# A change to a kernel

A Trainium2 kernel in raw Bass. Each change is traced through the code before it is run; then its result is given, and at the end why.

## The inputs

From the reference program:

~~~python
D_MODEL = 1024
BATCH = 1
SEQ = 2048
DEPTH = 1
MEM_LEN = 256
GLA_HEADS = 4
GLA_DK = D_MODEL // 16
GLA_DV = D_MODEL // 8
GLA_KW = GLA_HEADS * GLA_DK
GLA_WIDTH = GLA_HEADS * GLA_DV
GLA_GATE_RANK = 16
GLA_TAU = 16.0
GLA_CHUNK = 64
CONV_CH = D_MODEL // 4
CONV_WIDTH = 3
XA_HEADS = 4
XA_DH = D_MODEL // 16
XA_WIDTH = XA_HEADS * XA_DH
MIX_WIDTH = GLA_WIDTH + CONV_CH + XA_WIDTH
IN_SIZES = (GLA_KW, GLA_KW, GLA_WIDTH, GLA_WIDTH, GLA_GATE_RANK,
            CONV_CH, CONV_CH, CONV_CH, XA_WIDTH)
IN_COLS = sum(IN_SIZES)
D_FF = 4 * D_MODEL
LN_EPS = 1e-5
RMS_EPS = 1e-6
kernel_name = "hybrid_gla_shortconv_memxattn_deepnorm"
_drawn_inputs = setup_inputs
def setup_inputs(seed: int = 0) -> dict:
    key = jax.random.key(seed)
    ks = jax.random.split(key, 20)
    f32 = jnp.float32
    beta = (8.0 * DEPTH) ** -0.25
    def nrm(k, shape, scale):
        return jax.random.normal(k, shape, f32) * scale
    L = DEPTH
    return {
        "x": jax.random.normal(ks[0], (BATCH, SEQ, D_MODEL), f32),
        "mem": jax.random.normal(ks[1], (BATCH, MEM_LEN, D_MODEL), f32),
        "w_in": nrm(ks[2], (L, D_MODEL, IN_COLS), D_MODEL ** -0.5),
        "w_gate_up": nrm(ks[3], (L, GLA_GATE_RANK, GLA_KW), GLA_GATE_RANK ** -0.5),
        "b_gate": nrm(ks[4], (L, GLA_KW), 0.1),
        "conv_w": nrm(ks[5], (L, CONV_WIDTH, CONV_CH), CONV_WIDTH ** -0.5),
        "gla_norm_g": 1.0 + nrm(ks[6], (L, GLA_DV), 0.02),
        "w_mem_kv": nrm(ks[7], (L, D_MODEL, 2 * XA_WIDTH), D_MODEL ** -0.5),
        "w_out": nrm(ks[8], (L, MIX_WIDTH, D_MODEL), beta * MIX_WIDTH ** -0.5),
        "ln1_g": 1.0 + nrm(ks[9], (L, D_MODEL), 0.02),
        "ln1_b": nrm(ks[10], (L, D_MODEL), 0.02),
        "w_ff1": nrm(ks[11], (L, D_MODEL, D_FF), D_MODEL ** -0.5),
        "w_ff2": nrm(ks[12], (L, D_FF, D_MODEL), beta * D_FF ** -0.5),
        "ln2_g": 1.0 + nrm(ks[13], (L, D_MODEL), 0.02),
        "ln2_b": nrm(ks[14], (L, D_MODEL), 0.02),
    }
def setup_inputs(seed=0):
    import zlib
    import numpy as np
    out = dict(_drawn_inputs(seed))
    spreads = {}
    factors = {'b_gate': 6.1,
     'gla_norm_g': 22.899,
     'ln1_g': 2.734,
     'ln1_b': 2.766,
     'ln2_g': 7.522,
     'ln2_b': 7.883,
     'mem': 3.957,
     'w_mem_kv': 3.886}
    for name, (base, spread) in spreads.items():
        noise = np.random.default_rng([zlib.crc32(name.encode()), seed]).standard_normal(out[name].shape)
        drawn = base * np.exp(spread * noise) if base else spread * noise
        out[name] = __import__('jax').numpy.asarray(drawn.astype(out[name].dtype))
    for name, factor in factors.items():
        out[name] = (out[name] * factor).astype(out[name].dtype)
    return out
~~~

## The kernel

This version passes the check below. Parts that the changes do not touch are left out, as marked.

~~~python
from contextlib import ExitStack
import concourse.bass as bass
from concourse import mybir
F32 = mybir.dt.float32
F32R = mybir.dt.float32r
U8 = mybir.dt.uint8
ALU = mybir.AluOpType
ACT = mybir.ActivationFunctionType
AX_X = mybir.AxisListType.X
P = 128
BLK = 512
CH = 128
# ... lines 13 to 21 left out
J_OUT_A, J_XQ, J_Q, J_OUT_B, J_K, J_C0, J_H0, J_V = 0, 4, 6, 8, 12, 14, 15, 16
J_B0, J_G0, J_G1, J_C1, J_H1, J_B1, J_G2, J_G3 = range(20, 28)
GATE_TILE = [J_G0, J_G1, J_G2, J_G3]
# ... lines 25 to 40 left out
def hybrid_layer(nc, x, mem, w_in, w_gate_up, b_gate, conv_w, gla_norm_g, w_mem_kv, w_out,
                 ln1_g, ln1_b, w_ff1, w_ff2, ln2_g, ln2_b, normed, out):
    S, D = x.shape[1], x.shape[2]
    KT = D // P
    NBLK = S // BLK
# ... lines 46 to 61 left out
    SLOT_COL = {J_Q: 0, J_Q + 1: 128, J_K: 256, J_K + 1: 384, J_XQ: COL_XQ, J_XQ + 1: COL_XQ + 128,
                J_C0: COL_C, J_H0: COL_H, J_B0: COL_B, J_C1: COL_C + 128, J_H1: COL_H + 128, J_B1: COL_B + 128,
                J_G0: COL_G, J_G1: COL_G + 128, J_G2: COL_G + 256, J_G3: COL_G + 384}
    def slot_source(j):
        for half, j0 in ((0, J_OUT_A), (1, J_OUT_B)):
# ... lines 67 to 72 left out
    with ExitStack() as ctx:
# ... lines 74 to 86 left out
        ff = Shared()
        ff.g1_col = sb("g1_col", [P, KT])
        ff.b1_col = sb("b1_col", [P, KT])
        ff.stats = sb("f_stats", [P, NT, 2, 6])
        ff.mvar = sb("f_mvar", [P, NT, 2])
        ff.rstd = sb("f_rstd", [P, NT])
        ff.nmean = sb("f_nmean", [P, NT])
# ... lines 94 to 102 left out
            ff.relu = shared_sb("relu", [P, 2, 512])
# ... lines 104 to 179 left out
        ff.fm = [sc[0], sc[1], ob, aux]
        ff.fo = main
        ff.n_landed = [[sem(f"n_landed{hf}_{c}") for c in range(NT)] for hf in range(2)]
        ff.fm_done, ff.col_landed = sem("fm_done"), sem("col_landed")
        ff.fm_free = [sem(f"fm_free{i}") for i in range(4)]
        ff.row_landed, ff.init_step, ff.init_done = sem("row_landed"), sem("init_step"), sem("init_done")
        ff.x_hi_ready, ff.x_lo_ready = sem("x_hi_ready"), sem("x_lo_ready")
        ff.sem, ff.raw, ff.w_hi, ff.w_lo, ff.ident, ff.eps_ln = sem, raw, w_hi, w_lo, ident, eps_ln
        ff.raw_landed, ff.hi_done, ff.lo_done = raw_landed, hi_done, lo_done
        ff.main_free, ff.main_done, ff.stored = main_free, main_done, stored
        ff.first_slot = 28 * NBLK + 4
# ... lines 191 to 197 left out
        def slot_n(t, j):
            if isinstance(t, int) and t == 0 and j < 8:
                return j
            return 28 * t - 4 + j
        def turn(t, j):
            if isinstance(t, int) and t == 0 and j < 8:
                return j // 4
            return 7 * t - 1 + j // 4
        def raw_turn(t, j):
            if isinstance(t, int) and t == 0 and j < 8:
                return j // RAW
            return (4 // RAW) * (7 * t - 1) + j // RAW
        def following(t, j):
            if isinstance(t, int) and t == 0 and j < 8:
# ... lines 212 to 224 left out
        def _(sp):
            def load(t, j, source):
                if not (isinstance(t, int) and slot_n(t, j) < RAW):
# ... lines 228 to 240 left out
            for i in range(4):
                load(NBLK, i, slot_source(J_OUT_A + i))
# ... lines 243 to 252 left out
        def _(pool):
# ... lines 254 to 306 left out
            def decayed_high(t, hp):
                if isinstance(t, int) and t == 0 and hp == 0:
# ... lines 309 to 367 left out
        def _(pe):
# ... lines 369 to 406 left out
            def output_piece(t, j0, i, c):
                if j0 == J_OUT_A and c == 0:
# ... lines 409 to 486 left out
            def mixer_block(t, with_out):
# ... lines 488 to 490 left out
                for j in range(4):
                    x_transposes(j)
                    if with_out:
                        for c in range(4):
                            output_piece(t, J_OUT_A, j, c)
# ... lines 496 to 511 left out
                if with_out:
# ... lines 513 to 518 left out
                for j in range(4):
                    xattn_score(t, j)
                    for piece in parts[j][0]:
                        piece()
                    xattn_transpose(t, j)
                    for piece in parts[j][1]:
                        piece()
                    xattn_attend(t, j)
                for j in (J_K + 1, J_C0, J_H0) if with_out else (J_H0,):
# ... lines 528 to 552 left out
                    score(t, 1, c)
                    if c == 0:
                        transpose_k(t, 1)
                    quarters(3)
                    attend(t, 1, c)
                quarters(1)
                mean_square(t, 1, 0)
                quarters(1)
                mean_square(t, 1, 1)
                assert done == 32
            pe.wait_ge(const_done, 1)
            for m in range(2):
                pe.wait_ge(mem_landed[m], 16)
                transposes(m, 2 + m)
            pe.wait_ge(sc_free[0], 2)
            pe.wait_ge(sc_free[1], 2)
            for i in range(2):
                pe.wait_ge(lo_done, i + 1)
                for k in range(KT):
                    hi = w_hi[:, i, P * k:P * k + P]
                    lo = w_lo[:, i, P * k:P * k + P]
                    ins = three(main[i][:, 0:M], hi, lo, xT_hi[:, k, 0:M], xT_lo[:, k, 0:M], k == 0, k == KT - 1)
                ins.then_inc(main_done, 1)
            for i in range(2):
                pe.wait_ge(lo_done, 3 + i)
                for m in range(2):
                    for k in range(4):
                        tok = slice(P * m, P * m + P)
                        ins = three(main[2 + m][:, 0:256], xT_hi[:, 4 * i + k, tok], xT_lo[:, 4 * i + k, tok],
                                    w_hi[:, 2 + i, 256 * k:256 * k + 256], w_lo[:, 2 + i, 256 * k:256 * k + 256],
                                    i == 0 and k == 0, i == 1 and k == 3)
                    if i == 1:
                        ins.then_inc(main_done, 1)
            pe.wait_ge(const_done, 2)
            pe.wait_ge(low_split, 1)
            mixer_block(0, False)
            with pe.Fori(1, NBLK) as t:
                mixer_block(t, True)
            pe.wait_ge(sc_free[0], SC_USES * NBLK + 2)
            pe.wait_ge(sc_free[1], SC_USES * NBLK + 2)
            pe.wait_ge(ob_free, OB_USES * NBLK)
            pe.wait_ge(aux_free, AUX_USES * NBLK)
            for piece in range(32):
                half, i, c = piece // 16, piece // 4 % 4, piece % 4
# ... lines 597 to 604 stand in the diff
                    eng.wait_ge(main_done, j - 3 if j < 6 else 4)
                elif j >= 12:
                    eng.wait_ge(main_done, slot_n(0, j - 8) + 1)
                return
            p = j - 4
            group = {0: 0, 8: 1, 16: 2}.get(p - p % 4)
            if isinstance(t, int) and t == NBLK and p >= 4:
                group = 1
            if p < 0 or group is None or p % 4 == 3:
                eng.wait_ge(main_done, slot_n(t, p) + 1)
            else:
                eng.wait_ge(row_used, 9 * t - 6 + 3 * group + p % 4 + 1)
        @block.scalar
        def _(act):
            def split(t, j):
                act.wait_ge(raw_landed[j % RAW], 16 * (raw_turn(t, j) + 1))
                reuse(act, t, j)
                act.activation(w_hi[:, j % RING, :], raw[:, j % RAW, :], ACT.Copy).then_inc(hi_done, 1)
            def next_split(t, j):
                split(*following(t, j))
            def tile_done(t, j):
                act.wait_ge(main_done, slot_n(t, j) + 1)
            def xT_part(n, uses, b, j):
                act.wait_ge(sc_done[b], uses + 1)
                act.activation(xT_hi[:, 4 * b:4 * b + 4, P * j:P * j + P],
                               sc[b][:, :].rearrange("p (k n) -> p k n", k=4), ACT.Copy).then_inc(xt_hi_done, 1)
            def gate_in(t, i):
                if i < 2 and isinstance(t, int) and t == 0:
                    act.wait_ge(const_done, 3)
                    return
                if i in (2, 5):
                    j = J_H0 if i == 2 else J_H1
                    act.wait_ge(main_free[j % 4], turn(t, j) + 1)
                else:
                    act.wait_ge(yraw_ready, 6 * t + {0: -1, 1: 0, 3: 2, 4: 3}[i])
            def y_part(t, i):
                if i < 2:
                    if not (isinstance(t, int) and t == 0):
                        tile_done(t, J_OUT_B + 3)
                    src = xy_raw[:, i, :]
                    act.wait_ge(xy_copied, 4 * t + 4)
                    act.wait_ge(ob_free, OB_USES * t + OB_XA + 4)
                else:
                    act.wait_ge(yraw_ready, 6 * t + i - 2 + 1)
# ... lines 649 to 680 left out
                if c == 0:
                    act.wait_ge(yraw_ready, 6 * t + 3 * hp)
                act.activation(oT[:, :, CH * c:CH * c + CH], ob[:, 0:2 * CH].rearrange("p (e n) -> p e n", e=2),
                               ACT.Copy).then_inc(ob_free, 1)
            def square(t, hp):
                act.wait_ge(on_ready, 4 * t + 2 * hp)
                act.wait_ge(ob_free, OB_USES * t + OB_GLA + 4 * hp + 4)
                for e in range(2):
                    act.activation(rr[:, e, :], oT[:, e, :], ACT.Square).then_inc(sq_ready, 1)
            def inverse_rms(t, hp, e):
                use = AUX_USES * t + AUX_GLA + AUX_PAIR * hp + 5 + e
                act.wait_ge(aux_done, use + 1)
                act.activation(rr[:, e, :], aux[:, :], ACT.Ln, scale=1.0 / DV, bias=eps_rms[:, :]).then_inc(aux_free, 1)
                act.wait_ge(aux_free, use + 1)
                act.activation(rr[:, e, :], rr[:, e, :], ACT.Exp, scale=-0.5).then_inc(rms_ready, 1)
            def sigmoid(t, g, steps):
                tile_done(t, GATE_TILE[g])
                use = (1, 2, 4, 5)[g]
                gate_in(t, use)
                buf = gin[:, use % 2, :]
                steps.mark(act.activation(buf, main[GATE_TILE[g] % 4][:, :], ACT.Exp, scale=-1.0))
                steps.settle()
                steps.mark(act.activation(buf, buf, ACT.Ln, bias=ones[:, 0:1]))
                steps.settle()
                act.activation(buf, buf, ACT.Exp, scale=-1.0).then_inc(gin_ready, 1)
            def conv_c(t, ch):
                j = (J_C0, J_C1)[ch]
                tile_done(t, j)
                gate_in(t, 3 * ch)
                act.activation(gin[:, ch, :], main[j % 4][:, :], ACT.Copy).then_inc(main_free[j % 4], 1)
            def copy_tile(t, j, dst, scale=1.0):
                tile_done(t, j)
                act.activation(dst, main[j % 4][:, :], ACT.Copy, scale=scale).then_inc(main_free[j % 4], 1)
            def normalise(t, c, steps):
                act.wait_ge(ln_stats, 4 * (t - 1) + c + 1)
                steps.mark(act.activation(rstd[:, c:c + 1], mvar[:, c, 1:2], ACT.Ln, bias=eps_ln[:, :]))
                steps.settle()
                steps.mark(act.activation(rstd[:, c:c + 1], rstd[:, c:c + 1], ACT.Exp, scale=-0.5))
                steps.settle()
                steps.mark(act.activation(nmean[:, c:c + 1], nmean[:, c:c + 1], ACT.Copy, scale=rstd[:, c:c + 1]))
                steps.settle()
                act.activation(rows[:, c, :], rows[:, c, :], ACT.Identity, scale=rstd[:, c:c + 1],
                               bias=nmean[:, c:c + 1]).then_inc(ln_out, 1)
            def mixer_block(t, with_out, steps):
# ... lines 725 to 730 stand in the diff
                        split(0, J_Q + j - 1)
                if with_out:
                    next_split(t, J_OUT_A + 3)
                act.wait_ge(aux_done, AUX_USES * t + AUX_LOW + 1)
                act.wait_ge(y_ready, 8 * t)
                act.activation(lowT, aux[0:2 * RANK, :], ACT.Copy).then_inc(aux_free, 1)
                for i in range(2):
                    copy_tile(t, J_XQ + i, xqT[:, i, :], DK ** -0.5)
                    gate_copy(t, i, steps)
                    next_split(t, J_XQ + i)
                copy_tile(t, J_Q, qT[:, 0, :], DK ** -0.5)
                next_split(t, J_Q)
                for j in range(4):
                    act.wait_ge(xmax_ready, 4 * t + j + 1)
                    for e in range(2):
                        act.wait_ge(sc_done[e], SC_USES * t + 2 + SC_XA + 2 * j + 1)
                        for i in range(2):
                            ins = act.activation(xp[:, 2 * i + e, :], sc[e][:, M * i:M * i + M], ACT.Exp,
                                                 bias=xnmax[:, 2 * e + i:2 * e + i + 1],
                                                 accum_out=xsum[:, 2 * i + e:2 * i + e + 1])
                        ins.then_inc(sc_free[e], 1)
                    act.wait_ge(sc_done[0], SC_USES * t + 2 + SC_XA + 2 * j + 2)
                    act.activation(xpT[:, 0, :], sc[0][:, :], ACT.Copy).then_inc(sc_free[0], 1)
                    if j == 0:
                        copy_tile(t, J_Q + 1, qT[:, 1, :], DK ** -0.5)
                        next_split(t, J_Q + 1)
                    elif with_out:
                        next_split(t, J_OUT_B + j - 1)
                    elif j >= 2:
                        copy_tile(t, J_K + j - 2, kT[:, j - 2, :])
                        next_split(t, J_K + j - 2)
                    if j == 1:
                        exponentials(t, 0)
                    act.wait_ge(ob_done, OB_USES * t + OB_XA + j + 1)
                    for e in range(2):
                        r = slice(64 * e, 64 * e + 64)
                        src = ob[r, :].rearrange("p (i e n) -> p i e n", i=2, e=2)[:, :, e, :]
                        ins = act.activation(xy_raw[r, :, P * j:P * j + P], src, ACT.Copy)
                        if e == 0:
                            ins.then_inc(xy_copied, 1)
                        else:
                            ins.then_inc(ob_free, 1)
                if with_out:
                    next_split(t, J_OUT_B + 3)
# ... lines 775 to 778 left out
                if with_out:
                    copy_tile(t, J_K + 1, kT[:, 1, :])
                    next_split(t, J_K + 1)
                conv_c(t, 0)
                next_split(t, J_C0)
                next_split(t, J_H0)
                if with_out:
                    for c in range(4):
                        normalise(t, c, steps)
                copy_k_dec(t, 0)
                for i in range(3):
                    next_split(t, J_V + i)
                for i in range(4):
                    copy_tile(t, J_V + i, v_rows[:, i, :])
                next_split(t, J_V + 3)
                copy_o(t, 0, 0)
                copy_o(t, 0, 1)
                next_split(t, J_B0)
                copy_o(t, 0, 2)
                sigmoid(t, 0, steps)
                copy_o(t, 0, 3)
                next_split(t, J_G0)
                square(t, 0)
                exponentials(t, 1)
                inverse_rms(t, 0, 0)
                sigmoid(t, 1, steps)
                next_split(t, J_G1)
                y_part(t, 2)
                inverse_rms(t, 0, 1)
                next_split(t, J_C1)
                copy_k_dec(t, 1)
                y_part(t, 3)
                conv_c(t, 1)
                y_part(t, 4)
                copy_o(t, 1, 0)
                next_split(t, J_H1)
                copy_o(t, 1, 1)
                next_split(t, J_B1)
                copy_o(t, 1, 2)
                sigmoid(t, 2, steps)
                next_split(t, J_G2)
                copy_o(t, 1, 3)
                square(t, 1)
                inverse_rms(t, 1, 0)
# ... lines 823 to 829 stand in the diff
            split(0, 0)
            split(0, 1)
            for m in range(2):
                for b in range(2):
                    xT_part(0, m, b, m)
            split(0, 2)
            split(0, 3)
            act.wait_ge(small_landed, 16 * 7)
            act.activation(low[:, :, 0:RANK], low_raw, ACT.Copy).then_inc(low_hi_done, 1)
            for i in range(4):
                act.wait_ge(main_done, i + 1)
                if i < 2:
                    act.activation(mkT[:, i, :], main[i][:, 0:M], ACT.Copy).then_inc(main_free[i], 1)
                    split(0, 4 + i)
                else:
                    act.activation(mv[:, i - 2, :], main[i][:, 0:256], ACT.Copy).then_inc(main_free[i], 1)
            act.wait_ge(const_done, 2)
            steps = Steps(act, act_step, 0)
            mixer_block(0, False, steps)
            assert steps.count == ACT_STEPS_FIRST, steps.count
            with act.Fori(1, NBLK) as t:
                steps = Steps(act, act_step, ACT_STEPS_FIRST + ACT_STEPS * (t - 1))
                mixer_block(t, True, steps)
# ... lines 853 to 858 stand in the diff
                for k in range(4):
                    x_high(act, ff, 0, 4 * i + k)
            for i in range(9, 12):
                split(NBLK, i)
            for c in range(4):
                normalise(NBLK, c, steps)
        @block.vector
        def _(dve):
            def split(t, j):
                dve.wait_ge(hi_done, slot_n(t, j) + 1)
                dve.tensor_tensor(w_lo[:, j % RING, :], raw[:, j % RAW, :], w_hi[:, j % RING, :].bitcast(F32),
                                  ALU.subtract).then_inc(lo_done, 1)
            def next_split(t, j):
                split(*following(t, j))
            def tile_done(t, j):
                dve.wait_ge(main_done, slot_n(t, j) + 1)
            def xT_part(n, b, j):
                dve.wait_ge(xt_hi_done, n + 1)
                dst = (slice(None), slice(4 * b, 4 * b + 4), slice(P * j, P * j + P))
                dve.tensor_tensor(xT_lo[dst], sc[b][:, :].rearrange("p (k n) -> p k n", k=4), xT_hi[dst].bitcast(F32),
                                  ALU.subtract).then_inc(sc_free[b], 1)
            def log_decays(t, hp, steps):
                dve.wait_ge(soft_ready, 2 * t + hp + 1)
                steps.mark(dve.scalar_tensor_tensor(out=gate[:, hp, :], in0=gate[:, hp, :], scalar=0.0,
                                                    in1=rr[:, hp, :], op0=ALU.min, op1=ALU.subtract))
                steps.settle()
                for c in range(NCH):
                    steps.mark(dve.tensor_tensor_scan(gate[:, hp, CH * c:CH * c + CH], ones[:, :],
                                                      gate[:, hp, CH * c:CH * c + CH], 0.0, ALU.mult, ALU.add))
                steps.settle()
                steps.mark(dve.tensor_copy(b_last[:, hp, :], gate[:, hp, CH - 1:BLK:CH]))
                steps.settle()
            def exponents_q(t, hp):
                for l, s in enumerate(LEVELS):
                    b = level_view(gate[:, hp, :], s)
                    ref = b[:, :, s - 1:s].to_broadcast([P, BLK // (2 * s), s])
                    ins = dve.tensor_tensor(q_lev[:, l, 0, :].rearrange("p (n w) -> p n w", w=s), b[:, :, s:2 * s], ref,
                                            ALU.subtract)
                ins.then_inc(expo_ready, 1)
            def k_side(l):
                s = LEVELS[l]
                return k_top[:, :, :] if l == 6 else level_view(k_lev[:, l - 1, :], s)[:, :, 0:s]
            def exponents_k(t, hp):
                for l in range(1, 7):
# ... lines 903 to 923 left out
            def mask_scores(t, hp, c, steps):
                use = SC_USES * t + 2 + SC_GLA + 4 * hp + c + 1
                if isinstance(t, int) and t == 0 and hp == 0 and c == 0:
# ... lines 927 to 989 left out
                dve.wait_ge(main_free[h_tile % 4], turn(t, h_tile) + 1)
                y_place(t, 2 + 3 * ch)
                steps.mark(dve.tensor_scalar(acc, u[:, ch, 0:BLK], taps[:, ch, 0:1], None, ALU.mult))
                for w in (1, 2):
                    steps.settle()
                    steps.mark(dve.scalar_tensor_tensor(out=acc, in0=u[:, ch, w:w + BLK], scalar=taps[:, ch, w:w + 1],
                                                        in1=acc, op0=ALU.mult, op1=ALU.add))
                steps.settle()
                tile_done(t, j)
                dve.tensor_tensor(acc, acc, main[j % 4][:, :], ALU.mult).then_inc(yraw_ready, 1)
                dve.wait_ge(yraw_ready, 6 * t + 3 * ch + 1)
                dve.tensor_copy(xmax[:, 0:1], main[j % 4][:, 0:1]).then_inc(main_free[j % 4], 1)
            def output_tile(t, j0, half, c):
                tile_done(t, j0 + c)
                if half == 0:
                    dve.wait_ge(res_landed[c], 16 * t)
                dst = rows[:, c, 512 * half:512 * half + 512]
                dve.scalar_tensor_tensor(out=dst, in0=dst, scalar=ALPHA, in1=main[c][:, :],
                                         op0=ALU.mult, op1=ALU.add).then_inc(main_free[c], 1)
            def statistics(t, j0, c, steps):
                dve.wait_ge(main_free[c], turn(t, j0) + 1)
                for i in range(2):
                    steps.mark(dve.bn_stats(stats[:, c, i, :], rows[:, c, 512 * i:512 * i + 512]))
                steps.settle()
                dve.nop(nofuse=True)
                steps.mark(dve.bn_aggr(mvar[:, c, :], stats[:, c, :, :]))
                steps.settle()
                dve.tensor_scalar(nmean[:, c:c + 1], mvar[:, c, 0:1], -1.0, None, ALU.mult).then_inc(ln_stats, 1)
            def softmax_max(t, j, steps):
                for e in range(2):
                    dve.wait_ge(sc_done[e], SC_USES * t + 2 + SC_XA + 2 * j + 1)
                    steps.mark(dve.tensor_reduce(xmax[:, 2 * e:2 * e + 2],
                                                 sc[e][:, :].rearrange("p (i m) -> p i m", i=2), AX_X, ALU.max))
                steps.settle()
                dve.tensor_scalar(xnmax[:, :], xmax[:, :], -1.0, None, ALU.mult).then_inc(xmax_ready, 1)
            def softmax_norm(t, j, steps):
                for e in range(2):
                    dve.wait_ge(sc_free[e], SC_USES * t + 2 + SC_XA + 2 * j + 1)
                steps.mark(dve.reciprocal(xrec[:, :], xsum[:, :]))
                steps.settle()
                for h in range(4):
                    ins = dve.tensor_scalar(xp[:, h, :], xp[:, h, :], xrec[:, h:h + 1], None, ALU.mult)
                ins.then_inc(xp_ready, 1)
            def mixer_block(t, with_out, steps):
# ... lines 1034 to 1039 stand in the diff
                        split(0, J_Q + j - 1)
                if with_out:
                    next_split(t, J_OUT_A + 3)
                    for c in range(4):
                        output_tile(t, J_OUT_A, 0, c)
                for i in range(2):
                    next_split(t, J_XQ + i)
                    log_decays(t, i, steps)
                for j in range(4):
                    softmax_max(t, j, steps)
                    if j == 0:
                        exponents_q(t, 0)
                    if j == 3 and with_out:
                        output_tile(t, J_OUT_B, 1, 0)
                        output_tile(t, J_OUT_B, 1, 1)
                    softmax_norm(t, j, steps)
                    if j == 0:
                        next_split(t, J_Q)
                    if j == 3 and with_out:
                        output_tile(t, J_OUT_B, 1, 2)
                        output_tile(t, J_OUT_B, 1, 3)
                    dve.wait_ge(sc_done[1], SC_USES * t + 2 + SC_XA + 2 * j + 2)
                    dve.tensor_copy(xpT[:, 1, :], sc[1][:, :]).then_inc(sc_free[1], 1)
                    if j == 0:
                        exponents_k(t, 0)
                        next_split(t, J_Q + 1)
                    elif with_out:
                        next_split(t, J_OUT_B + j - 1)
                    elif j >= 2:
                        next_split(t, J_K + j - 2)
                if with_out:
                    next_split(t, J_OUT_B + 3)
                decayed(t, 0)
                if with_out:
                    next_split(t, J_K)
                    next_split(t, J_K + 1)
                    statistics(t, J_OUT_B, 0, steps)
                    statistics(t, J_OUT_B, 1, steps)
                next_split(t, J_C0)
                conv_input(t, 0, J_H0, steps)
                next_split(t, J_H0)
                if with_out:
                    statistics(t, J_OUT_B, 2, steps)
                    statistics(t, J_OUT_B, 3, steps)
                for i in range(3):
                    next_split(t, J_V + i)
                mask_scores(t, 0, 0, steps)
                next_split(t, J_V + 3)
                update_state(t, 0, 0)
                mask_scores(t, 0, 1, steps)
                update_state(t, 0, 1)
                mask_scores(t, 0, 2, steps)
                conv(t, 0, J_B0, steps)
                update_state(t, 0, 2)
                mask_scores(t, 0, 3, steps)
                silu(t, 0)
                exponents_q(t, 1)
                update_state(t, 0, 3)
                exponents_k(t, 1)
                next_split(t, J_B0)
                decayed(t, 1)
                next_split(t, J_G0)
                next_split(t, J_G1)
                mask_scores(t, 1, 0, steps)
                normalise_o(t, 0)
                gated(t, 0)
                silu(t, 1)
                gated(t, 1)
                update_state(t, 1, 0)
                mask_scores(t, 1, 1, steps)
                next_split(t, J_C1)
                conv_input(t, 1, J_H1, steps)
                update_state(t, 1, 1)
                mask_scores(t, 1, 2, steps)
                next_split(t, J_H1)
                update_state(t, 1, 2)
                mask_scores(t, 1, 3, steps)
                conv(t, 1, J_B1, steps)
                update_state(t, 1, 3)
                next_split(t, J_B1)
                silu(t, 2)
                next_split(t, J_G2)
                normalise_o(t, 1)
# ... lines 1123 to 1129 stand in the diff
            dve.memset(u[:, :, :], 0.0)
            for e in range(2):
                for h in range(2):
                    dve.memset(head_sum[64 * e:64 * e + 64, h:h + 1], float(e == h))
            split(0, 0)
            split(0, 1)
            for m in range(2):
                for b in range(2):
                    xT_part(2 * m + b, b, m)
            split(0, 2)
            split(0, 3)
            dve.wait_ge(low_hi_done, 1)
            dve.tensor_tensor(low[:, :, RANK:2 * RANK], low_raw, low[:, :, 0:RANK].bitcast(F32), ALU.subtract
                              ).then_inc(low_split, 1)
            split(0, 4)
            split(0, 5)
            dve.wait_ge(const_done, 2)
            steps = Steps(dve, dve_step, 0)
            mixer_block(0, False, steps)
            assert steps.count == DVE_STEPS_FIRST, steps.count
            with dve.Fori(1, NBLK) as t:
                steps = Steps(dve, dve_step, DVE_STEPS_FIRST + DVE_STEPS * (t - 1))
# ... lines 1152 to 1157 stand in the diff
                for k in range(4):
                    if i == 1:
                        output_tile(NBLK, 0, 0, k)
                    x_low(dve, ff, 0, 4 * i + k)
            split(NBLK, 9)
            split(NBLK, 10)
            for c in range(4):
                output_tile(NBLK, 4, 1, c)
            split(NBLK, 11)
            for c in range(4):
                statistics(NBLK, 4, c, steps)
        feed_forward(nc, block, ff, w1_v, w2_rows, out_rows, KT, HALF, NT, NFB)
def transpose_rows(pe, ff, hf, i):
    group, k = i // 8, i % 8
    pe.wait_ge(ff.fm_free[i % 4], 4 * hf + i // 4)
    for c in range(4):
        if k == 0:
            pe.wait_ge(ff.n_landed[hf][4 * group + c], 16)
        ins = pe.transpose(ff.fm[i % 4][:, P * c:P * c + P], ff.acc[hf][:, 4 * group + c, P * k:P * k + P],
                           ff.ident[:, :])
    ins.then_inc(ff.fm_done, 1)
def transposes_before(hf, i):
    return 80 * hf + i
def x_high(act, ff, hf, i):
    group, k = i // 8, i % 8
    act.wait_ge(ff.fm_done, transposes_before(hf, i) + 1)
    if i >= 2:
        act.wait_ge(ff.x_lo_ready, 16 * hf + i - 1)
    act.activation(ff.relu[:, i % 2, :], ff.fm[i % 4][:, :], ACT.Identity, scale=ff.g1_col[:, k:k + 1],
                   bias=ff.b1_col[:, k:k + 1]).then_inc(ff.fm_free[i % 4], 1)
    act.wait_ge(ff.fm_free[i % 4], 4 * hf + i // 4 + 1)
    act.activation(ff.xT_hi[:, k, 512 * group:512 * group + 512], ff.relu[:, i % 2, :], ACT.Copy
                   ).then_inc(ff.x_hi_ready, 1)
def x_low(dve, ff, hf, i):
    group, k = i // 8, i % 8
    tok = slice(512 * group, 512 * group + 512)
    dve.wait_ge(ff.x_hi_ready, 16 * hf + i + 1)
    dve.tensor_tensor(ff.xT_lo[:, k, tok], ff.relu[:, i % 2, :], ff.xT_hi[:, k, tok].bitcast(F32), ALU.subtract
                      ).then_inc(ff.x_lo_ready, 1)
def init_rows(pool, ff, hf):
    rows = ff.acc[hf]
    count = rows.shape[1]
    for c in range(count):
        pool.wait_ge(ff.fm_done, transposes_before(hf, 8 * (c // 4) + 8))
        pool.wait_ge(ff.init_step, 2 + count * hf + c)
# ... lines 1203 to 1212 left out
def feed_forward(nc, block, ff, w1_v, w2_rows, out_rows, KT, HALF, NT, NFB):
    sem, fm, fo, acc = ff.sem, ff.fm, ff.fo, ff.acc
    raw, w_hi, w_lo, ident, eps_ln = ff.raw, ff.w_hi, ff.w_lo, ff.ident, ff.eps_ln
    xT_hi, xT_lo, h_hi, h_lo, relu, h_raw = ff.xT_hi, ff.xT_lo, ff.h_hi, ff.h_lo, ff.relu, ff.h_raw
    g2_row, b2_row = ff.g2_row, ff.b2_row
    stats, mvar, rstd, nmean = ff.stats, ff.mvar, ff.rstd, ff.nmean
    raw_landed, hi_done, lo_done, fm_done = ff.raw_landed, ff.hi_done, ff.lo_done, ff.fm_done
    row_landed, init_done, x_lo_ready = ff.row_landed, ff.init_done, ff.x_lo_ready
# ... lines 1221 to 1223 left out
    relu_ready, hraw_ready, h_hi_ready, h_lo_ready = (
        sem("relu_ready"), sem("hraw_ready"), sem("h_hi_ready"), sem("h_lo_ready"))
# ... lines 1226 to 1235 left out
        return 16 * NFB * hf + 16 * fb + i
    def h_n(hf, fb, i):
        return 4 * NFB * hf + 4 * fb + i
    POOL_TAIL = 4
    @block.sync
    def _(sp):
        def load(hf, fb):
            for s in range(4):
                sp.wait_ge(lo_done, slot_n(hf, fb, s) - 1)
                if s < 2:
                    src = w1_v[:, :, bass.ds(2 * P * fb + P * s, P)]
                    dst = raw[:, s, :].rearrange("p (k n) -> p k n", k=KT)
                else:
                    src = w2_rows[bass.ds(2 * P * fb + P * (s - 2), P), :]
                    dst = raw[:, s - 2, :]
                sp.dma_start(dst, src).then_inc(raw_landed[s % 2], 16)
        with sp.Fori(0, NFB) as fb:
            load(0, fb)
        with sp.Fori(0, NFB) as fb:
            load(1, fb)
        for i, c in enumerate(range(POOL_TAIL, NT)):
            sp.wait_ge(tail_ready, i + 1)
            sp.dma_start(out_rows[HALF + P * c:HALF + P * c + P, :], acc[1][:, c, :]).then_inc(tail_stored, 16)
        sp.wait_ge(tail_stored, 16 * (NT - POOL_TAIL))
    @block.gpsimd
    def _(pool):
        init_rows(pool, ff, 1)
        for hf in range(2):
            for c in range(NT if hf == 0 else POOL_TAIL):
                pool.wait_ge(ln_out, NT * hf + c + 1)
                pool.tensor_tensor(acc[hf][:, c, :], acc[hf][:, c, :], g2_row[:, :], ALU.mult
                                   ).then_inc(scale_step, 1)
                pool.wait_ge(scale_step, NT * hf + c + 1)
                pool.tensor_tensor(acc[hf][:, c, :], acc[hf][:, c, :], b2_row[:, :], ALU.add
                                   ).then_inc(out_ready, 1)
                pool.wait_ge(out_ready, NT * hf + c + 1)
                pool.dma_start(out_rows[HALF * hf + P * c:HALF * hf + P * c + P, :], acc[hf][:, c, :]
                               ).then_inc(out_stored[c], 16)
        for c in range(NT):
            pool.wait_ge(out_stored[c], 32 if c < POOL_TAIL else 16)
    @block.tensor
    def _(pe):
        three = three_products(pe)
        def hidden(hf, fb):
            for i in range(4):
# ... lines 1281 to 1286 stand in the diff
                    col = slice(P * k, P * k + P)
                    ins = three(fm[i][:, :], w_hi[:, f, col], w_lo[:, f, col], xT_hi[:, k, tok], xT_lo[:, k, tok],
                                k == 0, k == KT - 1)
                ins.then_inc(fm_done, 1)
        def project(hf, fb, i):
            c, d = i // 2, i % 2
            if i == 0:
                pe.wait_ge(lo_done, slot_n(hf, fb, 3) + 1)
            if i % 8 == 0:
                pe.wait_ge(h_lo_ready, h_n(hf, fb, 2 + i // 4))
            if isinstance(fb, int) and hf == 0 and fb == 0 and i < 4:
                pe.wait_ge(ff.main_free[i], ff.first_slot // 4)
            pe.wait_ge(fo_free[i % 4], 4 * NFB * hf + 4 * fb + i // 4)
            tok = slice(P * c, P * c + P)
            for f in range(2):
                ins = three(fo[i % 4][:, :], h_hi[:, f, tok], h_lo[:, f, tok],
                            w_hi[:, 2 + f, 512 * d:512 * d + 512], w_lo[:, 2 + f, 512 * d:512 * d + 512],
                            f == 0, f == 1)
            ins.then_inc(fo_done, 1)
        def both(hf, fb):
# ... lines 1307 to 1313 stand in the diff
        hidden(0, NFB - 1)
        for i in range(16):
            project(0, NFB - 1, i)
# ... lines 1317 to 1323 stand in the diff
    @block.scalar
    def _(act):
        def split(hf, fb, s):
            act.wait_ge(raw_landed[s % 2], 16 * (ff.first_slot // 2 + 2 * NFB * hf + 2 * fb + s // 2 + 1))
            if s < 2 and isinstance(fb, int) and fb == 0:
                act.wait_ge(fm_done, fm_n(0, NFB - 1, s + 3))
            elif s < 2:
                act.wait_ge(fm_done, fm_n(hf, fb - 1, s + 3))
            else:
                act.wait_ge(fo_done, fo_n(hf, fb, 0))
            act.activation(w_hi[:, s, :], raw[:, s % 2, :], ACT.Copy).then_inc(hi_done, 1)
        def hidden(hf, fb):
# ... lines 1336 to 1341 stand in the diff
                               ).then_inc(h_hi_ready, 1)
        def normalise(hf, c):
            act.wait_ge(ln_stats, NT * hf + c + 1)
            act.activation(rstd[:, c:c + 1], mvar[:, c, 1:2], ACT.Ln, bias=eps_ln[:, :]).then_inc(ln_step, 1)
            act.wait_ge(ln_step, 3 * (NT * hf + c) + 1)
            act.activation(rstd[:, c:c + 1], rstd[:, c:c + 1], ACT.Exp, scale=-0.5).then_inc(ln_step, 1)
            act.wait_ge(ln_step, 3 * (NT * hf + c) + 2)
            act.activation(nmean[:, c:c + 1], nmean[:, c:c + 1], ACT.Copy, scale=rstd[:, c:c + 1]
                           ).then_inc(ln_step, 1)
            act.wait_ge(ln_step, 3 * (NT * hf + c) + 3)
            act.activation(acc[hf][:, c, :], acc[hf][:, c, :], ACT.Identity, scale=rstd[:, c:c + 1],
                           bias=nmean[:, c:c + 1]).then_inc(ln_out, 1)
        def block_but_last(hf, fb):
            if not (isinstance(fb, int) and hf == 0):
                split(hf, fb, 2)
                split(hf, fb, 3)
            hidden(hf, fb)
            split(hf, fb + 1, 0)
            split(hf, fb + 1, 1)
        for hf in range(2):
            block_but_last(hf, 0)
            if hf == 1:
                for c in range(NT):
                    normalise(0, c)
            with act.Fori(1, NFB - 1) as fb:
                block_but_last(hf, fb)
            split(hf, NFB - 1, 2)
            split(hf, NFB - 1, 3)
            hidden(hf, NFB - 1)
            if hf == 0:
                split(1, 0, 0)
                split(1, 0, 1)
                act.wait_ge(hraw_ready, h_n(1, 0, 0))
                for i in range(16):
                    x_high(act, ff, 1, i)
        for c in range(NT):
            normalise(1, c)
    @block.vector
    def _(dve):
        def split(hf, fb, s):
            dve.wait_ge(hi_done, slot_n(hf, fb, s) + 1)
            dve.tensor_tensor(w_lo[:, s, :], raw[:, s % 2, :], w_hi[:, s, :].bitcast(F32), ALU.subtract
                              ).then_inc(lo_done, 1)
        def hidden_tile(hf, fb, i):
            f, sb_ = i % 2, i // 2
            tok = slice(512 * sb_, 512 * sb_ + 512)
            dve.wait_ge(relu_ready, h_n(hf, fb, i) + 1)
            if not (isinstance(fb, int) and hf == 0 and fb == 0 and i < 2):
# ... lines 1390 to 1396 left out
        def add(hf, fb, i):
            c, d = i // 2, i % 2
            dve.wait_ge(fo_done, fo_n(hf, fb, i) + 1)
            if isinstance(fb, int) and fb == 0 and d == 0:
# ... lines 1401 to 1412 left out
        def block_but_last(hf, fb):
            if not (isinstance(fb, int) and hf == 0):
                split(hf, fb, 2)
                split(hf, fb, 3)
            for i in range(4):
                hidden_tile(hf, fb, i)
                if hf == 1 and isinstance(fb, int):
# ... lines 1420 to 1427 left out
        for hf in range(2):
# ... lines 1429 to 1465 left out
    B, S, D = inputs["x"].shape
# ... lines 1467 to 1471 left out
~~~

## The check

Each version is built for the chip and then run in the instruction-level simulator with its race detector on. The run must end, and the outputs must be finite and agree with the reference within bounds. A version can fail by a data race, a semaphore race, a deadlock, NaN or inf, wrong values, a read of memory that it has not written, or a refusal by the build. The simulator fills memory that was never written with NaN and refuses most reads of bytes that still belong to an earlier tile. The race detector takes semaphore waits and drains, with what follows from them, as order. Queue order serves between TensorE's matmuls and transposes, except in the row-tile case below; on another engine it does not order a compute instruction's write after an earlier compute instruction's read, whatever the distance. It also counts as data races, when nothing orders them, two engines on one PSUM bank and 32-partition quadrant, reads included; two matmuls from different row tiles of one tiling mode into one bank and quadrant; and two Pool instructions in which different Q7 cores both read or both write the same 16 partitions, the cores being counted from each operand's start partition. A wait on an engine's compute instruction covers its earlier compute instructions. Most reads of SBUF or PSUM bytes last written under another tensor's name are refused, padding included.

## Change 1, to the kernel above

~~~diff
--- before.py
+++ after.py
@@ -597,8 +597,8 @@
                 if half == 0 and c == 0:
                     pe.wait_ge(y_ready, 8 * (NBLK - 1) + K_READY[i])
                 row_piece(NBLK, 4 * half, i, c, y_hi, y_lo, 2 * K_ORDER[i])
-                if 8 <= piece < 24:
-                    transpose_rows(pe, ff, 0, piece - 8)
+                if 10 <= piece < 26:
+                    transpose_rows(pe, ff, 0, piece - 10)
         def reuse(eng, t, j):
             if isinstance(t, int) and t == 0 and j < 16:
                 if 4 <= j < 8:
@@ -725,6 +725,8 @@
                 for j in range(4):
                     for b in range(2):
                         xT_part(8 * t + 4 + 2 * j + b, SC_USES * t + 2 + SC_XT + j, b, j)
+                    if with_out and j == 0:
+                        split(t, J_OUT_A + 3)
                     if with_out and j > 0:
                         next_split(t, J_OUT_A + j - 1)
                     elif not with_out and j in (1, 2):
@@ -823,7 +825,6 @@
                 inverse_rms(t, 1, 1)
                 y_part(t, 5)
                 sigmoid(t, 3, steps)
-                next_split(t, J_G3)
                 y_part(t, 6)
                 y_part(t, 7)
             nc.scalar.preload_act_table_set("natural_log_exp_and_others")
@@ -853,6 +854,7 @@
                 assert steps.count == ACT_STEPS, steps.count
             steps = Steps(act, act_step, ACT_STEPS_FIRST + ACT_STEPS * (NBLK - 1))
             act.wait_ge(ff.col_landed, 32)
+            split(NBLK, 3)
             split(NBLK, 4)
             for i in range(4):
                 split(NBLK, 5 + i)
@@ -1034,6 +1036,8 @@
                 for j in range(4):
                     for b in range(2):
                         xT_part(8 * t + 4 + 2 * j + b, b, j)
+                    if with_out and j == 0:
+                        split(t, J_OUT_A + 3)
                     if with_out and j > 0:
                         next_split(t, J_OUT_A + j - 1)
                     elif not with_out and j in (1, 2):
@@ -1123,7 +1127,6 @@
                 gated(t, 2)
                 silu(t, 3)
                 gated(t, 3)
-                next_split(t, J_G3)
             dve.memset(q_lev[:, :, 1, :], 0.0)
             dve.memset(k_lev[:, :, :], 0.0)
             dve.memset(state[:, :, :, :], 0.0)
@@ -1152,6 +1155,7 @@
                 mixer_block(t, True, steps)
                 assert steps.count == DVE_STEPS, steps.count
             steps = Steps(dve, dve_step, DVE_STEPS_FIRST + DVE_STEPS * (NBLK - 1))
+            split(NBLK, 3)
             split(NBLK, 4)
             for i in range(4):
                 split(NBLK, 5 + i)
@@ -1281,6 +1285,9 @@
                 f, sb_ = i % 2, i // 2
                 if i < 2:
                     pe.wait_ge(lo_done, slot_n(hf, fb, f) + 1)
+                if isinstance(fb, int):
+                    pe.wait_ge(ff.fm_free[i], 4 * hf + 4)
+                    pe.wait_ge(x_lo_ready, 16 * hf + 8 * sb_ + 8)
                 pe.wait_ge(hraw_ready, h_n(hf, fb, 0))
                 tok = slice(512 * sb_, 512 * sb_ + 512)
                 for k in range(KT):
@@ -1307,7 +1314,6 @@
             hidden(hf, fb)
             for i in range(16):
                 project(hf, fb, i)
-        pe.wait_ge(x_lo_ready, 16)
         both(0, 0)
         with pe.Fori(1, NFB - 1) as fb:
             both(0, fb)
@@ -1317,7 +1323,6 @@
             if i == 0:
                 pe.wait_ge(hraw_ready, h_n(1, 0, 0))
             transpose_rows(pe, ff, 1, i)
-        pe.wait_ge(x_lo_ready, 32)
         both(1, 0)
         with pe.Fori(1, NFB) as fb:
             both(1, fb)
@@ -1336,6 +1341,8 @@
             for i in range(4):
                 f, sb_ = i % 2, i // 2
                 act.wait_ge(fm_done, fm_n(hf, fb, i) + 1)
+                if isinstance(fb, int) and i < 2:
+                    act.wait_ge(x_lo_ready, 16 * hf + 15 + i)
                 act.activation(relu[:, i % 2, :], fm[i][:, :], ACT.Relu).then_inc(relu_ready, 1)
                 act.wait_ge(hraw_ready, h_n(hf, fb, i) + 1)
                 act.activation(h_hi[:, f, 512 * sb_:512 * sb_ + 512], h_raw[:, i % 2, :], ACT.Copy
~~~

### Trace

1. The hunks in diff order.
- Tail pieces (PE): `transpose_rows(pe, ff, 0, ·)` moves from pieces 8..23 to 10..25. Touches `fm` (sc0, sc1, ob, aux), `fm_done`, `fm_free`.
- ACT and DVE `mixer_block`: `split(t, J_OUT_A + 3)` is added after the j = 0 `xT_part` pair when `with_out`; the closing `next_split(t, J_G3)` is removed. Touches ring slot 3, `raw`, `hi_done`, `lo_done`.
- ACT and DVE after the loop: `split(NBLK, 3)` is added.
- PE FF `hidden`: waits on `ff.fm_free[i]` and `x_lo_ready` for an integer `fb`; the whole-half waits `x_lo_ready` 16 and 32 are removed.
- ACT FF `hidden`: wait on `x_lo_ready` before writing `relu`, for i < 2.

2. Is each slot still split exactly once, in order? `slot_n(t, j)` is 28t-4+j. `next_split(t, J_G3)` stands at slot 28t+23, and with four splits of lead it produced 28t+27, which is (t+1, 3). Block 0 used to produce (1,3); now block 1 does, at j = 0. Block NBLK-1 used to produce (NBLK,3); now the line after the loop does. In a block, j = 1 calls `next_split(t, J_OUT_A)`, which is (t,4), after (t,3). ACT and DVE place the calls alike, so `hi_done` and `lo_done` still count slots in order. With SEQ 2048, NBLK is 4: (1,3) is slot 27 and (4,3) is slot 111. The body of `following` is partly left out, but its lead of four is fixed by `split(0, 4 + i)` and the printed sequence.

3. Does the moved split overwrite live weights? `reuse(act, t, 3)` has p = -1, so it waits `main_done` for `slot_n(t, -1) + 1` = 28t-4, the count after G3 of block t-1, which is the tile that used ring slot 3. For `split(NBLK, 3)`, the test `p >= 4` is false, so the same branch serves. DVE writes `w_lo` only after `hi_done`. The `raw` buffer is guarded by `raw_landed[j % RAW]` at the same turn. Closed.

4. Can the later split deadlock the mixer loop? PE does `x_transposes(0)`, output row 0, `x_transposes(1)`, and so on. The split of (t,3) needs only `sc_done` of the j = 0 transposes, the landed raw tile and G3 of the previous block. Row 0 needs slot (t,0), split in the previous block. Row 3 comes after `x_transposes(3)`, well after (t,3) is available. The lo wait inside the row piece is left out. SP's load of the slot two further on now waits longer; the SP loop body is left out. Slot (t,4) already waited for j = 1 transposes, so only a load between those two positions could matter, and none is printed.

5. Does removing the block-end split drop an ordering? On ACT, `sigmoid(t, 3, steps)` calls `tile_done` on G3 itself, and `y_part(t, 6)` has its own `yraw_ready` wait. On DVE the lost wait was `hi_done`; where another block follows, the next DVE work is `xT_part`, which waits `xt_hi_done`, an ACT increment later than all of block t. ACT's write of `xT_hi` follows `sc_done` from PE transposes issued after the G3 matmuls. The Trainium skill's TensorE page says MATMULs start and complete in program order, so G3's reads are over. Steps counters are untouched, since `split` marks nothing.

6. Tail, by hand. ACT: `col_landed`, slots 3, 4, then i = 0: slot 5 and `x_high` 0..3. Slot 4 needs `row_used` for row 0 (piece 3), slot 5 for row 1 (piece 7). `x_high` 0..3 need transposes at pieces 10..13; pieces 12 and 13 need slot 3, already split. i = 1: slot 6 needs row 2 (piece 11); `x_high` 4..7 need transposes at pieces 14..17. Piece 16 writes `main[0]`, so it needs DVE's `output_tile(NBLK, 0, 0, 0)`.

7. Does that close a cycle? DVE at i = 1: k = 0 takes output tile 0 (piece 12), then `x_low(4)` (transpose at piece 14). k = 1: tile 1 (piece 13), `x_low(5)` (piece 15). k = 2: tile 2 (piece 14), then `x_low(6)`, whose transpose follows piece 16; that needs `main_free[0]`, given at k = 0. k = 3: tile 3 (piece 15), then `x_low(7)` after piece 17, which needs `main_free[1]`, given at k = 1. No cycle; pieces 18 and 19 need tiles 2 and 3, both taken before `x_low(7)`.

8. The rest of the tail. i = 2: slot 7 waits `main_done` of the fourth half-0 tile (piece 15); `x_high` 8..11 need pieces 18..21, and pieces 20..23 need slot 5. i = 3: slot 8 uses group 1 row 0 (piece 19); `x_high` 12..15 need pieces 22..25, and pieces 24..27 need slot 6. Pieces 28..31 need slot 7. All are split earlier. Transpose 15 waits `fm_free[3]` at 3, from `x_high(11)`. Closed. `col_landed` now precedes slot 3: its issuing lines are left out, but half 1 already hung on it through slot 4, and it loads separate tensors.

9. FF `hidden(0, 0)`: does PE overwrite a bank still being read? `fm_free[i]` is incremented by `x_high` i, i+4, i+8, i+12 per half; a value of 4 means all four readers of that bank are done. `x_high` is the last reader, since `x_low` reads `relu`. ACT may still be reading another `fm` bank while PE writes this one; the PSUM page states that different banks run clean, and [P,512] fp32 is one bank. For hf = 1 the value is 8, matching the total.

10. Are the moving operands ready? i = 0, 1 read tokens 0..511, written by `x_low` 0..7: the wait is 16hf+8. i = 2, 3 read 512..1023: the wait is 16hf+16. `x_lo_ready` is incremented only by DVE, each time after `x_hi_ready`, so `xT_hi` is covered. At `hidden(0, NFB-1)` the values are already met. At `hidden(1, 0)` they are 24 and 32; DVE reached 32 in the earlier version before any hidden matmul, so nothing now depends on those matmuls. In the register loops the waits are absent, but PE has passed 16 or 32 in the integer call before.

11. Can `relu` be overwritten under a reader? With the old PE wait gone, hidden tile 0 may finish while `x_low(14)` or `x_low(15)` reads `relu`. ACT writes `relu[:, 0]` at i = 0, after `x_lo_ready` 16hf+15: `x_low(14)`, the last even reader, is done. At i = 1 the value is 16hf+16: `x_low(15)`. ACT's own Copy read of `relu` is covered too, since `x_low` waited for `x_hi_ready`. Tiles 2 and 3 follow `hraw_ready` of tiles 0 and 1. ACT's call order puts `x_high` 0..15 before this wait, so no cycle arises.

12. Other users of the removed wait. DVE `hidden_tile` follows `x_low` on its own queue and waits `relu_ready`, which now lies behind the ACT waits. The `h_hi` write waits `hraw_ready`. `fm_n` counts are unchanged, because the 16 transposes still precede `hidden`, and `transposes_before` keeps 80 per half. Pool's `init_rows` uses the same `fm_done` thresholds, met by the same transposes. Every changed instruction uses existing operands; nothing new is allocated.

13. Weighing. The riskiest new access is the early `relu` write against `x_low`'s read, closed by `act.wait_ge(x_lo_ready, 16 * hf + 15 + i)`; next are the `fm` banks, closed by `pe.wait_ge(ff.fm_free[i], 4 * hf + 4)`. The remaining uncertainty is the unprinted SP order behind the later slot 3. The forecast is a pass.

Verdict before the run: it passes the check (chance of passing: 88 in 100).

### Result

The version passed the check.

## Why change 1 passed

A near version failed with a data race:

~~~text
RaceCondition: Single-core race (core 0)
WRITE(relu) without proper synchronization with prior op READ(relu) which is DVE instruction #1625, but this WRITE is only synchronized with DVE instructions through #1623.
Prior Instruction I-8204 : DVE TensorTensor wait:S[x_hi_ready]>=31 out=[dt.float32r@f_xT_lo_set+6656:[[8192, 128], [1, 512]]] in=[dt.float32@relu_set:[[1024, 128], [1, 512]], dt.float32@f_xT_hi_set+6656:[[8192, 128], [1, 512]]] op=AluOpType.subtract  update:S[x_lo_ready]++1
[cut]
~~~

From that version to this one:

~~~diff
--- before.py
+++ after.py
@@ -1342,4 +1342,6 @@
                 f, sb_ = i % 2, i // 2
                 act.wait_ge(fm_done, fm_n(hf, fb, i) + 1)
+                if isinstance(fb, int) and i < 2:
+                    act.wait_ge(x_lo_ready, 16 * hf + 15 + i)
                 act.activation(relu[:, i % 2, :], fm[i][:, :], ACT.Relu).then_inc(relu_ready, 1)
                 act.wait_ge(hraw_ready, h_n(hf, fb, i) + 1)
~~~

The easiest place to break is the start of the second half. The change removes `pe.wait_ge(x_lo_ready, 32)`. The first hidden tile's own wait on `x_lo_ready` is now only `pe.wait_ge(x_lo_ready, 16 * hf + 8 * sb_ + 8)`, which is 24. ACT itself has waited only to 30, in `x_high` 15 (`16 * hf + i - 1`), so it is ordered after `x_low` 13. It then writes `relu[:, 0]` with the Relu of tile 0.

The near version's message fits this. The reader waits `x_hi_ready` at 31 = 16 + 14 + 1, and its offset 6656 = 6·1024 + 512 is k = 6, group 1. So it is `x_low` 14, which reads `relu[:, 0]`. The message names only a write to `relu`; in the printed code the next writer of `relu[:, 0]` is tile 0's Relu in `hidden(1, 0)`, and the repair adds a wait only before the Relus of tiles 0 and 1. The rule, from the check, is that semaphore waits and drains, with what follows from them, count as order; no wait orders this ACT write after that DVE read.

`act.wait_ge(x_lo_ready, 16 * hf + 15 + i)` gives 31 before `relu[:, 0]` and 32 before `relu[:, 1]`, so `x_low` 14 and 15 are done. In the first half ACT's `normalise(NBLK, c, steps)` already waits `ln_stats`, which DVE raises after `x_low` 15. Before the change, the wait for 32 reached ACT through `fm_done`.

On a chip. No chip run of this version is shown, and a pass in the simulator leaves that open.

The trace in hindsight. The forecast was right, and step 11 decided it: its values 15 and 16 above 16hf are the ones that cover `x_low` 14 and 15. Step 11 treats both halves alike; the exposed one is the second, as the near version's message shows. Steps 2 and 4 rested partly on left-out lines (`following`, SP's loop), step 8 on the issue of `col_landed`, and step 12 partly on the unprinted DVE order of the second half. The pass settles the deadlock doubt of steps 4 and 13 for the simulator: the later split of slot 3 does not stop the loads.

To carry over. When a wait for a whole set is split into waits for parts, list every other buffer that the old wait protected through later semaphores, here `relu` through `fm_done`, and check that its next writer has its own wait up to the last reader.
